# Hybrid conformer-convolution and chunked spatial-gating layer with gated per-token embedding

A Trainium2 kernel in Tile, and a series of changes to it. Each change is traced through the code, then its result is given.

Five `unit` calls each run 16 pairs of 128-row blocks through a 1024 by 1024 matrix product. `group` forms it from seven block products accumulated in the PSUM banks `A`, `B`, `D` and `E`, with every operand split into a high and a low part. Generators held in five `Background` queues (transposes, normalizations, convolution steps, weight loads and stores) are traced a few steps at a time by `between(i)`. SBUF tiles share fixed slot counts per tag, such as 7 for `big` and 14 for `w`, and DRAM scratch tiles carry results from one unit to the next. Semaphores come from the recorded accesses to each tile, so the order in which the code traces reads and writes fixes what waits for what.

## The reference

~~~python
import math
import jax, jax.numpy as jnp
from jax import lax
import numpy as np
D_MODEL = 1024
BATCH = 1
SEQ = 4096
DEPTH = 1
D_PLE = 256
D_MIX = D_MODEL
D_CONV = D_MIX // 2
D_SGU = D_MIX - D_CONV
CONV_GROUPS = 8
CONV_WIDTH = 31
N_SGU_HEADS = 8
SGU_HEAD_DIM = D_SGU // N_SGU_HEADS
CHUNK = 128
LN_EPS = 1e-5
ALPHA = (2 * DEPTH) ** 0.25
BETA = (8 * DEPTH) ** -0.25
D_IN = 3 * D_CONV + 3 * D_SGU
kernel_name = "hybrid_conformer_conv_chunked_sgu_deepnorm"
def _layer_norm(x, g, b):
    xf = x.astype(jnp.float32)
    mu = jnp.mean(xf, axis=-1, keepdims=True)
    var = jnp.mean(jnp.square(xf - mu), axis=-1, keepdims=True)
    y = (xf - mu) * lax.rsqrt(var + LN_EPS)
    return (y * g.astype(jnp.float32) + b.astype(jnp.float32)).astype(x.dtype)
def _causal_depthwise_conv(a, w, b):
    out = lax.conv_general_dilated(
        a, w[:, None, :].astype(a.dtype),
        window_strides=(1,),
        padding=[(CONV_WIDTH - 1, 0)],
        dimension_numbers=("NWC", "WIO", "NWC"),
        feature_group_count=a.shape[-1])
    return out + b
def _conformer_conv_branch(a_val, a_gate, a_z, conv_w, conv_b, ln_g, ln_b):
    a = a_val * jax.nn.sigmoid(a_gate)
    a = _causal_depthwise_conv(a, conv_w, conv_b)
    a = jax.nn.silu(_layer_norm(a, ln_g, ln_b))
    return a * jax.nn.silu(a_z)
def _chunked_sgu_branch(b_u, b_v, b_z, ln_g, ln_b, w_s, b_s):
    bsz, seq, _ = b_u.shape
    u = jax.nn.gelu(b_u, approximate=False)
    v = _layer_norm(jax.nn.gelu(b_v, approximate=False), ln_g, ln_b)
    vh = v.reshape(bsz, seq // CHUNK, CHUNK, N_SGU_HEADS, SGU_HEAD_DIM)
    mask = jnp.tril(jnp.ones((CHUNK, CHUNK), dtype=bool))
    w = jnp.where(mask[None], w_s, jnp.zeros((), w_s.dtype))
    sv = jnp.einsum("hts,bcshd->bcthd", w, vh)
    sv = sv + jnp.transpose(b_s)[None, None, :, :, None]
    sv = sv.reshape(bsz, seq, D_SGU)
    return (u * sv) * jax.nn.silu(b_z)
def setup_inputs(seed: int = 0) -> dict:
    key = jax.random.key(seed)
    ks = jax.random.split(key, 20)
    f32 = jnp.float32
    nrm = lambda k, shape, s: jax.random.normal(k, shape, f32) * s
    return {
        "x": nrm(ks[0], (BATCH, SEQ, D_MODEL), 1.0),
        "p": nrm(ks[1], (DEPTH, BATCH, SEQ, D_PLE), 1.0),
        "ln_emb_g": 1.0 + nrm(ks[2], (D_MODEL,), 0.02),
        "ln_emb_b": nrm(ks[3], (D_MODEL,), 0.02),
        "w_in": nrm(ks[4], (DEPTH, D_MODEL, D_IN), D_MODEL ** -0.5),
        "conv_w": nrm(ks[5], (DEPTH, CONV_WIDTH, D_CONV), CONV_WIDTH ** -0.5),
        "conv_b": nrm(ks[6], (DEPTH, D_CONV), 0.02),
        "conv_ln_g": 1.0 + nrm(ks[7], (DEPTH, D_CONV), 0.02),
        "conv_ln_b": nrm(ks[8], (DEPTH, D_CONV), 0.02),
        "sgu_ln_g": 1.0 + nrm(ks[9], (DEPTH, D_SGU), 0.02),
        "sgu_ln_b": nrm(ks[10], (DEPTH, D_SGU), 0.02),
        "w_s": nrm(ks[11], (DEPTH, N_SGU_HEADS, CHUNK, CHUNK), CHUNK ** -0.5),
        "b_s": 1.0 + nrm(ks[12], (DEPTH, N_SGU_HEADS, CHUNK), 0.02),
        "w_out": nrm(ks[13], (DEPTH, D_MIX, D_MODEL), BETA * D_MIX ** -0.5),
        "post_ln_g": 1.0 + nrm(ks[14], (DEPTH, D_MODEL), 0.02),
        "post_ln_b": nrm(ks[15], (DEPTH, D_MODEL), 0.02),
        "w_ple": nrm(ks[16], (DEPTH, D_PLE, D_MODEL), D_PLE ** -0.5),
        "w_ple_gate": nrm(ks[17], (DEPTH, D_MODEL, D_MODEL), D_MODEL ** -0.5),
        "b_ple_gate": nrm(ks[18], (DEPTH, D_MODEL), 0.02),
    }
def reference(x, p, ln_emb_g, ln_emb_b, w_in, conv_w, conv_b, conv_ln_g, conv_ln_b,
              sgu_ln_g, sgu_ln_b, w_s, b_s, w_out, post_ln_g, post_ln_b,
              w_ple, w_ple_gate, b_ple_gate):
    splits = [D_CONV, 2 * D_CONV, 3 * D_CONV, 3 * D_CONV + D_SGU, 3 * D_CONV + 2 * D_SGU]
    h = _layer_norm(x, ln_emb_g, ln_emb_b)
    for i in range(DEPTH):
        proj = jnp.einsum("bsd,de->bse", h, w_in[i])
        a_val, a_gate, a_z, b_u, b_v, b_z = jnp.split(proj, splits, axis=-1)
        y_a = _conformer_conv_branch(a_val, a_gate, a_z, conv_w[i], conv_b[i],
                                     conv_ln_g[i], conv_ln_b[i])
        y_b = _chunked_sgu_branch(b_u, b_v, b_z, sgu_ln_g[i], sgu_ln_b[i], w_s[i], b_s[i])
        y = jnp.concatenate([y_a, y_b], axis=-1)
        mix = jnp.einsum("bse,ed->bsd", y, w_out[i])
        h = _layer_norm(ALPHA * h + mix, post_ln_g[i], post_ln_b[i])
        pe = jnp.einsum("bsk,kd->bsd", p[i], w_ple[i])
        gate = jax.nn.sigmoid(jnp.einsum("bsd,de->bse", h, w_ple_gate[i]) + b_ple_gate[i])
        h = h + gate * pe
    return h
_first_inputs = setup_inputs
def setup_inputs(seed=0):
    import zlib
    import numpy as np
    out = dict(_first_inputs(seed))
    spreads = {}
    factors = {'ln_emb_g': 3.013,
     'ln_emb_b': 3.255,
     'conv_b': 8.0,
     'conv_ln_g': 8.0,
     'conv_ln_b': 8.0,
     'sgu_ln_g': 8.0,
     'sgu_ln_b': 8.0,
     'b_s': 8.0,
     'post_ln_g': 3.197,
     'post_ln_b': 3.19,
     'b_ple_gate': 8.0}
    for name, (base, spread) in spreads.items():
        noise = np.random.default_rng([zlib.crc32(name.encode()), seed]).standard_normal(out[name].shape)
        drawn = base * np.exp(spread * noise) if base else spread * noise
        out[name] = __import__('jax').numpy.asarray(drawn.astype(out[name].dtype))
    for name, factor in factors.items():
        out[name] = (out[name] * factor).astype(out[name].dtype)
    return out
_narrow_inputs = setup_inputs
def setup_inputs(seed=0):
    out = dict(_narrow_inputs(seed))
    wider = {'conv_ln_g': 11.63,
     'conv_ln_b': 12.0,
     'sgu_ln_g': 6.43,
     'sgu_ln_b': 6.14,
     'b_s': 4.39,
     'post_ln_g': 3.27,
     'post_ln_b': 3.26,
     'b_ple_gate': 9.54}
    for name, times in wider.items():
        mean = out[name].mean()
        out[name] = (mean + times * (out[name] - mean)).astype(out[name].dtype)
    return out
_drawn_inputs = setup_inputs
def setup_inputs(seed=0):
    import zlib
    import numpy as np
    out = dict(_drawn_inputs(seed))
    spreads = {}
    factors = {}
    for name, (base, spread) in spreads.items():
        noise = np.random.default_rng([zlib.crc32(name.encode()), seed]).standard_normal(out[name].shape)
        drawn = base * np.exp(spread * noise) if base else spread * noise
        out[name] = __import__('jax').numpy.asarray(drawn.astype(out[name].dtype))
    for name, factor in factors.items():
        out[name] = (out[name] * factor).astype(out[name].dtype)
    return out
~~~

## The kernel

This version passes the check below.

~~~python
from contextlib import ExitStack
import concourse.bass as bass
import concourse.tile as tile
from concourse import mybir
from concourse.masks import make_identity
from concourse._compat import with_exitstack
F32 = mybir.dt.float32
F32R = mybir.dt.float32r
AF = mybir.ActivationFunctionType
ALU = mybir.AluOpType
ADD, SUB, MUL = ALU.add, ALU.subtract, ALU.mult
PSUM = bass.MemoryType.PSUM
DRAM = bass.MemoryType.DRAM
P = 128
S = 4096
D = 1024
KT = D // P
TB = 512
NB = S // TB
C = 512
CT = C // P
W31 = 31
NE = 16
SB = 1024
NS = S // SB
HALO = NE - 1
NH = 8
HD = C // NH
NP = S // (2 * P)
EPS = 1e-5
ALPHA = 2.0 ** 0.25
ORDER = (1, 5, 6, 3, 7, 2, 4)
ROW = {1: 0, 2: 1, 3: 2, 4: 3, 5: 4, 6: 5, 7: 6}
class Background:
    def __init__(self):
        self.items = []
    def add(self, gen):
        self.items.append(gen)
    def step(self, n):
        while n > 0 and self.items:
            try:
                next(self.items[0])
                n -= 1
            except StopIteration:
                self.items.pop(0)
    def drain(self):
        while self.items:
            self.step(1)
@with_exitstack
def hybrid_layer_kernel(
    ctx: ExitStack,
    tc: tile.TileContext,
    x: bass.AP,
    pT: bass.AP,
    wq: bass.AP,
    wp: bass.AP,
    ws: bass.AP,
    cw: bass.AP,
    cb: bass.AP,
    erow: bass.AP,
    srow: bass.AP,
    crow: bass.AP,
    prow: bass.AP,
    grow: bass.AP,
    bsv: bass.AP,
    out: bass.AP,
):
    nc = tc.nc
    dma = nc.sync.dma_start
    act = nc.scalar.activation
    tt = nc.vector.tensor_tensor
    ptt = nc.gpsimd.tensor_tensor
    stt = nc.vector.scalar_tensor_tensor
    ID = AF.Identity
    const = ctx.enter_context(tc.tile_pool(name="const", bufs=1))
    dram = ctx.enter_context(tc.tile_pool(name="dram", bufs=1, space=DRAM))
    pool = ctx.enter_context(tc.tile_pool(name="pool", bufs=1))
    psum = ctx.enter_context(tc.tile_pool(name="psum", bufs=1, space=PSUM))
    def wtile(name):
        return pool.tile([P, 4, C], F32R, tag="w", name=name, bufs=14)
    def big(shape, name, dt=F32):
        return pool.tile(shape, dt, tag="big", name=name, bufs=7)
    def atile(name):
        return pool.tile([P, 4, P], F32R, tag="a", name=name, bufs=14)
    def utile(shape, name, dt=F32):
        return pool.tile(shape, dt, tag="u", name=name, bufs=7)
    def pbank(tag, name, bufs=1):
        return psum.tile([P, C], F32, tag=tag, name=name, bufs=bufs)
    def sbank(name):
        return pbank("S", name, 2)
    def quad(t):
        return t.rearrange("p (k x) -> p k x", k=4)
    def flat(t):
        return t.rearrange("p k x -> p (k x)")
    ident = const.tile([P, P], F32, name="ident")
    make_identity(nc, ident)
    nhalf = const.tile([P, 2], F32, name="nhalf")
    nc.gpsimd.memset(nhalf, -0.5)
    cw_sb = const.tile([P, CT, W31], F32, name="cw_sb")
    cs_sb = const.tile([P, CT, NE], F32, name="cs_sb")
    cb_sb = const.tile([P, CT], F32, name="cb_sb")
    bs_sb = const.tile([P, NH], F32, name="bs_sb")
    hT = [dram.tile([2, P, D], F32, name=f"hT{p}") for p in range(NP)]
    zT = [dram.tile([2, P, D], F32, name=f"zT{p}") for p in range(NP)]
    qD = [dram.tile([P, 7, C], F32, name=f"qD{p}") for p in range(NP)]
    aD = [dram.tile([CT, P, 2, SB // 2], F32, name=f"aD{b}") for b in range(NS)]
    cD = [dram.tile([CT, P, SB // P, 2, P // 2], F32, name=f"cD{b}") for b in range(NS)]
    uD = [dram.tile([4, P, C], F32, name=f"uD{b}") for b in range(NB)]
    ybD = [dram.tile([2, P, C], F32, name=f"ybD{p}") for p in range(NP)]
    azD = [dram.tile([2, P, C], F32, name=f"azD{p}") for p in range(NP)]
    twD = [None] + [dram.tile([7, P, 4, C], F32, name=f"twD{u}") for u in range(1, 5)]
    def pair(t):
        return t.rearrange("j p d -> p j d")
    def moments(halves, mv):
        st = pool.tile([P, 2, 6], F32, tag="st", name="st", bufs=4)
        for i, h in enumerate(halves):
            nc.vector.bn_stats(st[:, i, :], h)
        nc.vector.bn_aggr(mv, st[:, 0 : len(halves), :])
    def mvtile(n):
        t = pool.tile([P, 2, 2], F32, tag="mv", name="mv", bufs=6)
        return t[:, 0:n, :]
    def scale_bias(mv):
        n = mv.shape[1]
        nb = pool.tile([P, 2], F32, tag="nb", name="nb", bufs=6)
        nc.vector.tensor_scalar(mv[:, :, 1], mv[:, :, 1], EPS, None, op0=ADD)
        ptt(mv[:, :, 1], mv[:, :, 1], nhalf[:, 0:n], op=ALU.pow)
        for j in range(n):
            nc.gpsimd.tensor_scalar(
                nb[:, j : j + 1], mv[:, j, 0:1], mv[:, j, 1:2], -1.0, op0=MUL, op1=MUL
            )
        return nb
    def split_weight(stg):
        hi, lo = wtile("whi"), wtile("wlo")
        for c in range(2):
            cs = slice(2 * c, 2 * c + 2)
            act(hi[:, cs], stg[:, cs], ID)
            tt(lo[:, cs], stg[:, cs], hi[:, cs].bitcast(F32), op=SUB)
        return hi, lo
    def combos(u):
        for c in range(4):
            q = big([P, 4, C], "bq")
            for i in range(2):
                for j in range(2):
                    dma(q[:, 2 * i + j], wq[u, i, j][:, c])
            yield
            for n, k in ((1, 0), (2, 2), (3, 3)):
                dma(twD[u][ROW[n]][:, c], q[:, k])
            ptt(q[:, 0], q[:, 1], q[:, 0], op=SUB)
            dma(twD[u][ROW[5]][:, c], q[:, 0])
            yield
            ptt(q[:, 1], q[:, 3], q[:, 1], op=SUB)
            dma(twD[u][ROW[7]][:, c], q[:, 1])
            yield
            ptt(q[:, 3], q[:, 3], q[:, 0], op=SUB)
            dma(twD[u][ROW[6]][:, c], q[:, 3])
            yield
            ptt(q[:, 2], q[:, 2], q[:, 3], op=SUB)
            dma(twD[u][ROW[4]][:, c], q[:, 2])
            yield
    def first_operands(W):
        stg = {}
        for ij in ((0, 0), (0, 1), (1, 1), (1, 0)):
            stg[ij] = big([P, 4, C], "wst")
            for c in range(2):
                cs = slice(2 * c, 2 * c + 2)
                dma(stg[ij][:, cs], wq[0][ij][:, cs])
        b11, b12, b22, b21 = (stg[ij] for ij in ((0, 0), (0, 1), (1, 1), (1, 0)))
        def sub(dst, a, b):
            for c in range(2):
                cs = slice(2 * c, 2 * c + 2)
                tt(dst[:, cs], a[:, cs], b[:, cs], op=SUB)
        W[1] = split_weight(b11)
        sub(b11, b12, b11)
        W[5] = split_weight(b11)
        W[3] = split_weight(b22)
        sub(b12, b22, b12)
        sub(b22, b22, b11)
        W[6] = split_weight(b22)
        W[7] = split_weight(b12)
        W[2] = split_weight(b21)
        sub(b21, b21, b22)
        W[4] = split_weight(b21)
    def left(src, eng):
        hi, lo = atile("ahi"), atile("alo")
        act(hi, src, ID)
        eng.tensor_tensor(lo, src, hi.bitcast(F32), op=SUB)
        return hi, lo
    def left_kept(p, L):
        qa, qb = big([P, 4, C], "qa"), big([P, 3, C], "qb")
        dma(qa, qD[p][:, 0:4])
        dma(qb, qD[p][:, 4:7])
        yield
        for i, n in enumerate(ORDER):
            L[n] = left(quad((qa[:, i] if i < 4 else qb[:, i - 4])), nc.gpsimd)
            yield
    def rows_left(L, rows, keep=None):
        zq = big([P, 4, C], "zq") if keep is not None else None
        def put(n, src):
            if keep is not None:
                dma(keep[:, ORDER.index(n)], flat(src))
        def turn(n, j, half):
            tp = sbank("tp")
            for kk in range(4):
                k = 4 * half + kk
                nc.tensor.transpose(
                    out=tp[:, kk * P : (kk + 1) * P], in_=rows[:, j, k * P : (k + 1) * P],
                    identity=ident,
                )
            if keep is not None:
                act(zq[:, n], tp, ID)
            return quad(tp)
        t21 = turn(2, 1, 0)
        if keep is None:
            a21 = utile([P, 4, P], "a21")
            act(a21, t21, ID)
        else:
            a21 = quad(zq[:, 2])
        yield
        t22 = turn(3, 1, 1)
        s1 = utile([P, 4, P], "s1")
        tt(s1, t22, a21, op=ADD)
        put(5, s1)
        L[5] = left(s1, nc.gpsimd)
        yield
        L[4] = left(t22, nc.vector)
        yield
        t11 = turn(0, 0, 0)
        L[1] = left(t11, nc.vector)
        yield
        s2 = utile([P, 4, P], "s2")
        tt(s2, s1, t11, op=SUB)
        put(6, s2)
        L[6] = left(s2, nc.gpsimd)
        yield
        s3 = utile([P, 4, P], "s3")
        tt(s3, t11, a21, op=SUB)
        put(7, s3)
        L[7] = left(s3, nc.gpsimd)
        yield
        t12 = turn(1, 0, 1)
        s4 = utile([P, 4, P], "s4")
        tt(s4, t12, s2, op=SUB)
        put(3, s4)
        L[3] = left(s4, nc.gpsimd)
        yield
        L[2] = left(t12, nc.vector)
        if keep is not None:
            for n, i in ((1, 0), (2, 1), (4, 3)):
                put(n, quad(zq[:, i]))
        yield
    def product(ps, n, L, W, start):
        ah, al = L[n]
        wh, wl = W[n]
        kw = dict(skip_group_check=True)
        for k in range(4):
            nc.tensor.matmul(ps, lhsT=ah[:, k, :], rhs=wh[:, k, :], start=start and k == 0, stop=False, **kw)
            nc.tensor.matmul(ps, lhsT=ah[:, k, :], rhs=wl[:, k, :], start=False, stop=False, **kw)
            nc.tensor.matmul(ps, lhsT=al[:, k, :], rhs=wh[:, k, :], start=False, stop=k == 3, **kw)
    def open_banks():
        z = atile("zero")
        nc.gpsimd.memset(z.bitcast(F32), 0.0)
        for tag in ("A", "D"):
            nc.tensor.matmul(pbank(tag, "seed"), lhsT=z[:, 0, :], rhs=flat(z), start=True, stop=True)
    def group(L, W, add, to12, to22, between, scale=None):
        def plus(dst, ps, i):
            if add is None:
                act(dst, ps, ID)
            elif scale is None:
                tt(dst, ps, add[i], op=ADD)
            else:
                stt(dst, add[i], scale, ps, op0=MUL, op1=ADD)
        pb = pbank("B", "pb")
        pe = pbank("E", "pe")
        product(pb, 1, L, W, True)
        product(pe, 5, L, W, True)
        pa = pbank("A", "pa")
        plus(pa, pb, 0)
        s5 = utile([P, C], "s5")
        plus(s5, pe, 3)
        between(0)
        product(pb, 6, L, W, False)
        u2 = utile([P, C], "u2")
        plus(u2, pb, 1)
        between(1)
        product(pe, 3, L, W, False)
        tt(to12, pe, u2, op=ADD)
        between(2)
        product(pb, 7, L, W, False)
        pd = pbank("D", "pd")
        plus(pd, pb, 2)
        tt(to22, pb, s5, op=ADD)
        between(3)
        product(pa, 2, L, W, False)
        between(4)
        product(pd, 4, L, W, False)
        between(5)
        return pa, pd
    def conv(b, ct):
        n = SB // 2
        ca = pool.tile([P, 2, HALO + n], F32, tag="ca", name="ca", bufs=2)
        zy = pool.tile([P, HALO - 1 + n], F32, tag="zy", name="zy", bufs=1)
        if b == 0:
            nc.gpsimd.memset(ca[:, :, 0:HALO], 0.0)
        else:
            dma(ca[:, :, 0:HALO], aD[b - 1][ct][:, :, n - HALO :])
        dma(ca[:, :, HALO:], aD[b][ct])
        e, o = ca[:, 0], ca[:, 1]
        ptt(zy, e[:, 1:], o[:, 0 : HALO - 1 + n], op=SUB)
        ptt(e, e, o, op=SUB)
        even, odd = (pbank("acc", "acc", 2) for _ in range(2))
        for k in range(NE):
            w, src = cs_sb[:, ct, k : k + 1], o[:, k : k + n]
            if k == 0:
                nc.vector.tensor_scalar(even, src, w, cb_sb[:, ct : ct + 1], op0=MUL, op1=ADD)
            else:
                stt(even, src, w, even, op0=MUL, op1=ADD)
            yield
        for k in range(NE):
            if k < NE - 1:
                src = zy[:, k : k + n]
                dst = src if k == NE - 2 else odd
                stt(dst, src, cw_sb[:, ct, 2 * k + 1 : 2 * k + 2], odd if k else even, op0=MUL, op1=ADD)
                yield
            src = e[:, k : k + n]
            stt(
                src if k == NE - 1 else even, src, cw_sb[:, ct, 2 * k : 2 * k + 1], even,
                op0=MUL, op1=ADD,
            )
            yield
        for h, src in ((0, e[:, HALO:]), (1, zy[:, HALO - 1 :])):
            dma(cD[b][ct][:, :, h], src.rearrange("p (t m) -> p t m", m=P // 2))
        convolved.append((b, ct))
    convolved = []
    bg = Background()
    bg_x = Background()
    bg_w = Background()
    bg_conv = Background()
    bg_post = Background()
    def load_operands(u, W):
        for n in ORDER:
            stg = big([P, 4, C], "wst")
            dma(stg, twD[u][ROW[n]])
            W[n] = split_weight(stg)
            yield
    def broadcast(src, n, name, tile_of=big):
        t = tile_of([P, n, src.shape[-1]], name)
        for i in range(n):
            dma(t[:, i], src[i : i + 1, :].partition_broadcast(P))
        return t
    def unit(u, L, W, next_left, next_first, body, quota, conv_quota):
        for p in range(NP):
            Lnext, Wnext = {}, {}
            last = p + 1 == NP
            if not last:
                bg.add(next_left(p + 1, Lnext))
            elif next_first is not None:
                bg.add(next_first(Lnext))
                bg_w.drain()
                bg_w.add(load_operands(u + 1, Wnext))
            def between(i):
                bg.step(quota)
                bg_post.step(2)
                bg_x.step(1)
                if last and u + 1 < 5:
                    bg_w.step(2 if i == 5 else 1)
                else:
                    bg_w.step(1)
                bg_conv.step(conv_quota)
            body(p, L, W, between)
            bg.drain()
            bg_x.drain()
            if last:
                bg_w.drain()
                W = Wnext
            L = Lnext
        return L, W
    X = {}
    def load_x(p):
        X[p] = big([P, 2, D], "xr")
        for j in range(2):
            dma(X[p][:, j], x[(2 * p + j) * P : (2 * p + j + 1) * P, :])
    def h_rows(p, eng):
        r = X[p]
        mv = mvtile(2)
        for j in (1, 0):
            moments([r[:, j, 0:C], r[:, j, C:]], mv[:, j, :])
        yield
        nb = scale_bias(mv)
        for j in (1, 0):
            act(r[:, j], r[:, j], ID, scale=mv[:, j, 1:2], bias=nb[:, j : j + 1])
            eng.tensor_tensor(r[:, j], r[:, j], eb[:, 0], op=MUL)
            eng.tensor_tensor(r[:, j], r[:, j], eb[:, 1], op=ADD)
            dma(hT[p][j], r[:, j])
            yield
    load_x(0)
    W = {}
    eb = broadcast(erow, 2, "eb")
    for _ in h_rows(0, nc.vector):
        pass
    open_banks()
    L = {}
    for _ in rows_left(L, X.pop(0), qD[0]):
        pass
    first_operands(W)
    dma(cw_sb, cw)
    nc.vector.tensor_copy(cs_sb, cw_sb[:, :, 0::2])
    tt(cs_sb[:, :, 0 : NE - 1], cs_sb[:, :, 0 : NE - 1], cw_sb[:, :, 1::2], op=ADD)
    dma(cb_sb, cb)
    dma(bs_sb, bsv)
    load_x(1)
    for _ in h_rows(1, nc.vector):
        pass
    def left_a(p, L):
        return rows_left(L, X.pop(p), qD[p])
    def a_out(p, c):
        at = big([P, CT, 2, P], "at")
        for j in range(2):
            tp = sbank("ta")
            for ct in range(CT):
                nc.tensor.transpose(
                    out=tp[:, ct * P : (ct + 1) * P], in_=c[j][:, ct * P : (ct + 1) * P],
                    identity=ident,
                )
            act(
                at[:, :, :, j * 64 : (j + 1) * 64],
                tp.rearrange("p (c h m) -> p c h m", c=CT, h=2), ID,
            )
            yield
        t0 = (p % 4) * P
        for ct in range(CT):
            dma(aD[p // 4][ct][:, :, t0 : t0 + P], at[:, ct])
        if p % 4 == 3:
            for ct in range(CT):
                bg_conv.add(conv(p // 4, ct))
    def body_a(p, L, W, between):
        if p + 2 < NP:
            load_x(p + 2)
            bg_x.add(h_rows(p + 2, nc.gpsimd))
        if p == 3:
            bg_w.add(combos(1))
        c12, c22 = utile([P, C], "c12"), utile([P, C], "c22")
        pa, pd = group(L, W, None, c12, c22, between)
        for ps, c in ((pa, c12), (pd, c22)):
            act(c, c, AF.Sigmoid)
            tt(c, ps, c, op=MUL)
        bg_post.drain()
        bg_post.add(a_out(p, (c12, c22)))
    L, W = unit(0, L, W, left_a, lambda L: left_kept(0, L), body_a, 2, 2)
    bg_post.drain()
    sgb = [broadcast(srow[i : i + 1, :], 1, "sgb", utile) for i in range(2)]
    wsx = big([P, 2, NH, P], "wsx", F32R)
    wsf = big([P, NH, P], "wsf")
    dma(wsf, ws)
    for h in range(2):
        half = wsf[64 * h : 64 * (h + 1)].rearrange("p n (i m) -> p n i m", i=2)
        nc.gpsimd.affine_select(
            out=half, in_=half, pattern=[[0, NH], [1, 2], [2, 64]], compare_op=ALU.is_ge,
            fill=0.0, base=-h, channel_multiplier=-2,
        )
    act(wsx[:, 0], wsf, ID)
    tt(wsx[:, 1], wsf, wsx[:, 0].bitcast(F32), op=SUB)
    V = {}
    def mix(b, g4, vh, vl):
        for hp in range(NH // 2):
            sp = sbank("sp").rearrange("p (i t d) -> p i t d", i=2, t=4)
            for i in range(2):
                h = 2 * hp + i
                hc = slice(h * HD, (h + 1) * HD)
                nc.tensor.matmul(sp[:, i], lhsT=wsx[:, 0, h], rhs=vh[:, :, hc], start=True, stop=False)
                nc.tensor.matmul(sp[:, i], lhsT=wsx[:, 0, h], rhs=vl[:, :, hc], start=False, stop=False)
                nc.tensor.matmul(sp[:, i], lhsT=wsx[:, 1, h], rhs=vh[:, :, hc], start=False, stop=True)
            for i in range(2):
                h = 2 * hp + i
                hc = slice(h * HD, (h + 1) * HD)
                stt(g4[:, :, hc], sp[:, i], bs_sb[:, h : h + 1], g4[:, :, hc], op0=ADD, op1=MUL)
            yield
        dma(pair(uD[b]), g4)
    def body_b(p, L, W, between):
        if p == 1:
            bg_w.add(combos(2))
        if p % 2 == 0:
            V["h"], V["l"] = big([P, 4, C], "vh", F32R), big([P, 4, C], "vl", F32R)
        c12, c22 = utile([P, C], "v1"), utile([P, C], "v2")
        def norm_v(j, v):
            i = 2 * (p % 2) + j
            act(v, v, AF.Gelu)
            mv = mvtile(1)
            moments([v], mv[:, 0, :])
            nb = scale_bias(mv)
            act(v, v, ID, scale=mv[:, 0, 1:2], bias=nb[:, 0:1])
            ptt(v, v, sgb[0][:, 0], op=MUL)
            ptt(v, v, sgb[1][:, 0], op=ADD)
            act(V["h"][:, i], v, ID)
            ptt(V["l"][:, i], v, V["h"][:, i].bitcast(F32), op=SUB)
        def between_b(i):
            if i == 2:
                norm_v(0, c12)
            elif i == 3:
                norm_v(1, c22)
            between(i)
        pa, pd = group(L, W, None, c12, c22, between_b)
        bg_post.drain()
        if p % 2 == 0:
            V["g"] = big([P, 4, C], "g4")
        for j, ps in ((0, pa), (1, pd)):
            act(V["g"][:, 2 * (p % 2) + j], ps, AF.Gelu)
        if p % 2 == 1:
            bg_post.add(mix(p // 2, V["g"], V["h"], V["l"]))
    L, W = unit(1, L, W, left_kept, lambda L: left_kept(0, L), body_b, 2, 3)
    bg_post.drain()
    def body_c(p, L, W, between):
        if p == 1:
            bg_w.add(combos(3))
        us = big([P, 2, C], "us")
        dma(us, pair(uD[p // 2][2 * (p % 2) : 2 * (p % 2) + 2]))
        az = big([P, 2, C], "az")
        pa, pd = group(L, W, None, az[:, 0], az[:, 1], between)
        act(az, az, AF.Silu)
        dma(pair(azD[p]), az)
        for j, ps in ((0, pa), (1, pd)):
            zz = utile([P, C], "zz")
            act(zz, ps, AF.Silu)
            ptt(us[:, j], us[:, j], zz, op=MUL)
        dma(pair(ybD[p]), us)
    Y, CZ, H = {}, {}, {}
    def load_y(p):
        b, q = p // 4, p % 4
        while (b, CT - 1) not in convolved:
            bg_conv.step(1)
        cz = big([P, 2, 2, C], "cz")
        dma(
            flat(cz[:, 0]).rearrange("p (c x) -> p c x", c=CT),
            cD[b][:, :, 2 * q : 2 * q + 2].rearrange("c p j h m -> p c (j h m)"),
        )
        dma(cz[:, 1], pair(azD[p]))
        CZ[p] = cz
        Y[p] = big([P, 2, D], "y")
        dma(Y[p][:, :, C:], pair(ybD[p]))
    def y_rows(p):
        load_y(p)
        yield
        cz, y = CZ.pop(p), Y[p]
        cc = flat(cz[:, 0]).rearrange("p (c j x) -> p c j x", c=CT, j=2)
        for j in (1, 0):
            tp = sbank("tc")
            for ct in range(CT):
                nc.tensor.transpose(
                    out=tp[:, ct * P : (ct + 1) * P],
                    in_=cc[:, ct, j],
                    identity=ident,
                )
            mv = mvtile(1)
            moments([tp], mv[:, 0, :])
            nb = scale_bias(mv)
            ya = y[:, j, 0:C]
            act(ya, tp, ID, scale=mv[:, 0, 1:2], bias=nb[:, 0:1])
            yield
            ptt(ya, ya, cgb[0][:, 0], op=MUL)
            ptt(ya, ya, cgb[1][:, 0], op=ADD)
            act(ya, ya, AF.Silu)
            ptt(ya, ya, cz[:, 1, j], op=MUL)
            yield
    def left_y(p, L):
        return rows_left(L, Y.pop(p))
    def load_h(p):
        H[p] = big([P, 2, D], "hr")
        dma(H[p], pair(hT[p]))
    def first_y(L):
        for _ in y_rows(0):
            yield
        yield from left_y(0, L)
        load_h(0)
    cgb = []
    def first_y_(L):
        for i in range(2):
            cgb.append(broadcast(crow[i : i + 1, :], 1, "cgb", utile))
        yield from first_y(L)
    L, W = unit(2, L, W, left_kept, first_y_, body_c, 2, 3)
    for _ in y_rows(1):
        pass
    def body_d(p, L, W, between):
        if p == 1:
            bg_w.add(combos(4))
        h = H.pop(p)
        if p + 1 < NP:
            load_h(p + 1)
        if p + 2 < NP:
            bg_x.add(y_rows(p + 2))
        z = big([P, 2, D], "z")
        pa, pd = group(
            L, W, [h[:, 0, 0:C], h[:, 0, C:], h[:, 1, 0:C], h[:, 1, C:]],
            z[:, 0, C:], z[:, 1, C:], between, scale=ALPHA,
        )
        for j, ps in ((0, pa), (1, pd)):
            mv = mvtile(1)
            moments([ps, z[:, j, C:]], mv[:, 0, :])
            nb = scale_bias(mv)
            for dst, src in ((z[:, j, 0:C], ps), (z[:, j, C:], z[:, j, C:])):
                act(dst, src, ID, scale=mv[:, 0, 1:2], bias=nb[:, 0:1])
            dma(zT[p][j], z[:, j])
    Z = {}
    def load_z(p):
        Z[p] = big([P, 2, D], "zr")
        dma(Z[p], pair(zT[p]))
    def z_rows(p):
        load_z(p)
        yield
        for j in (1, 0):
            ptt(Z[p][:, j], Z[p][:, j], pb_[0][:, 0], op=MUL)
            ptt(Z[p][:, j], Z[p][:, j], pb_[0][:, 1], op=ADD)
            yield
    pb_ = []
    def first_z(L):
        pb_.append(broadcast(prow, 2, "prow"))
        yield from z_rows(0)
        yield from rows_left(L, Z[0])
    L, W = unit(3, L, W, left_y, first_z, body_d, 2, 2)
    wp_hi, wp_lo = big([P, 2, D], "wph", F32R), big([P, 2, D], "wpl", F32R)
    wps = big([P, 2, D], "wps")
    dma(wps, wp.rearrange("k p e -> p k e"))
    for k in range(2):
        act(wp_hi[:, k], wps[:, k], ID)
        tt(wp_lo[:, k], wps[:, k], wp_hi[:, k].bitcast(F32), op=SUB)
    gb = broadcast(grow, 1, "gb")[:, 0]
    for _ in z_rows(1):
        pass
    def left_z(p, L):
        return rows_left(L, Z[p])
    def body_e(p, L, W, between):
        rows = Z.pop(p)
        if p + 2 < NP:
            bg_x.add(z_rows(p + 2))
        pf = utile([P, 2, 256], "pf")
        dma(pf, pT[p])
        ph, pl = utile([P, 2, 256], "ph", F32R), utile([P, 2, 256], "pl", F32R)
        act(ph, pf, ID)
        tt(pl, pf, ph.bitcast(F32), op=SUB)
        c12, c22 = utile([P, C], "c12"), utile([P, C], "c22")
        def gate(j, half, src):
            cs = slice(half * C, (half + 1) * C)
            sg = src if half else utile([P, C], "sg")
            act(sg, src, AF.Sigmoid)
            pp = sbank("pp")
            ts = slice(j * P, (j + 1) * P)
            for k in range(2):
                for l, r in ((ph, wp_hi), (ph, wp_lo), (pl, wp_hi)):
                    nc.tensor.matmul(
                        pp, lhsT=l[:, k, ts], rhs=r[:, k, cs],
                        start=k == 0 and l is ph and r is wp_hi, stop=k == 1 and l is pl,
                    )
            tt(sg, pp, sg, op=MUL)
            tt(rows[:, j, cs], rows[:, j, cs], sg, op=ADD)
            dma(out[2 * p + j][:, cs], rows[:, j, cs])
        def between_e(i):
            if i == 3:
                gate(0, 1, c12)
            elif i == 4:
                gate(1, 1, c22)
            between(i)
        pa, pd = group(L, W, [gb[:, 0:C], gb[:, C:]] * 2, c12, c22, between_e)
        gate(0, 0, pa)
        gate(1, 0, pd)
    unit(4, L, W, left_z, None, body_e, 2, 0)
_OUT = (S // P, P, D)
def kernel(**inputs):
    import numpy as np
    import concourse.bacc as _bacc
    import concourse.tile as _tile
    from concourse import mybir as _mybir
    from concourse.bass_utils import run_bass_kernel_spmd as _run
    g = {k: np.asarray(v) for k, v in inputs.items()}
    w_in = g["w_in"][0]
    def cols(*offsets):
        return np.concatenate([w_in[:, o * C : (o + 1) * C] for o in offsets], axis=1)
    def quarters(w):
        return w.reshape(2, 4, P, 2, C).transpose(0, 3, 2, 1, 4)
    def per_part(v, n):
        return v.reshape(n, P).T
    def even_first(v, n):
        k = v.shape[n] // P
        s = v.shape[:n] + (k, P // 2, 2) + v.shape[n + 1 :]
        return v.reshape(s).swapaxes(n + 1, n + 2).reshape(v.shape)
    units = [cols(0, 1), cols(3, 4), cols(5, 2), g["w_out"][0], g["w_ple_gate"][0]]
    arrays = {
        "x": even_first(g["x"].reshape(S, D), 0),
        "pT": even_first(g["p"].reshape(S, 2 * P), 0).reshape(NP, 256, 2, P).transpose(0, 3, 2, 1),
        "wq": np.stack([quarters(w) for w in units]),
        "wp": g["w_ple"][0].reshape(2, P, D),
        "ws": even_first(even_first(g["w_s"][0].transpose(2, 0, 1), 0), 2),
        "cw": g["conv_w"][0].T.reshape(CT, P, W31).transpose(1, 0, 2),
        "cb": per_part(g["conv_b"][0], CT),
        "erow": np.stack([g["ln_emb_g"], g["ln_emb_b"]]),
        "srow": np.stack([g["sgu_ln_g"][0], g["sgu_ln_b"][0]]),
        "crow": np.stack([g["conv_ln_g"][0], g["conv_ln_b"][0]]),
        "prow": np.stack([g["post_ln_g"][0], g["post_ln_b"][0]]),
        "grow": g["b_ple_gate"][:1],
        "bsv": even_first(g["b_s"][0].T, 0),
    }
    nc = _bacc.Bacc(
        "TRN2", target_bir_lowering=False, num_devices=1, dynamic_dma_scratch_size=512
    )
    feed, args = {}, []
    for name, a in arrays.items():
        a = np.ascontiguousarray(a)
        feed[f"in_{name}"] = a
        args.append(
            nc.dram_tensor(f"in_{name}", a.shape, _mybir.dt.from_np(a.dtype), kind="ExternalInput").ap()
        )
    args.append(nc.dram_tensor("out_0", _OUT, _mybir.dt.float32, kind="ExternalOutput").ap())
    with _tile.TileContext(nc, schedule_with_timeline_sim=True) as tc:
        hybrid_layer_kernel(tc, *args)
    r = _run(nc, [feed], core_ids=[0])
    o = r.results[0]["out_0"].reshape(S // P, 2, P // 2, D)
    return o.swapaxes(1, 2).reshape(1, S, D)
~~~

## The check

Each version is built for the chip and then run in the instruction-level simulator with its race detector on. The run must end, and the outputs must be finite and agree with the reference within bounds. A version can fail by a data race (a PSUM bank conflict among them), a semaphore race, a deadlock, NaN or inf, wrong values, a read of memory that it has not written, or a refusal by the build. The simulator fills memory that was never written with NaN and refuses most reads of bytes that still belong to an earlier tile. Tile gives a tile its slot at its first write; tiles of one tag take their slots in the order in which the code first writes them, while other ready work may be reordered; a deadlock over slots is found when the kernel is built.

## Change 1, to the kernel above

~~~diff
--- before.py
+++ after.py
@@ -575,9 +575,21 @@
         for i in range(2):
             cgb.append(broadcast(crow[i : i + 1, :], 1, "cgb", utile))
         yield from first_y(L)
-    L, W = unit(2, L, W, left_kept, first_y_, body_c, 2, 3)
+    L, W = unit(2, L, W, left_kept, first_y_, body_c, 2, 10)
     for _ in y_rows(1):
         pass
+    def z_out(p, z):
+        mv = mvtile(2)
+        for j in range(2):
+            moments([z[:, j, 0:C], z[:, j, C:]], mv[:, j, :])
+            yield
+        nb = scale_bias(mv)
+        yield
+        yield
+        for j in range(2):
+            act(z[:, j], z[:, j], ID, scale=mv[:, j, 1:2], bias=nb[:, j : j + 1])
+            dma(zT[p][j], z[:, j])
+            yield
     def body_d(p, L, W, between):
         if p == 1:
             bg_w.add(combos(4))
@@ -592,12 +604,9 @@
             z[:, 0, C:], z[:, 1, C:], between, scale=ALPHA,
         )
         for j, ps in ((0, pa), (1, pd)):
-            mv = mvtile(1)
-            moments([ps, z[:, j, C:]], mv[:, 0, :])
-            nb = scale_bias(mv)
-            for dst, src in ((z[:, j, 0:C], ps), (z[:, j, C:], z[:, j, C:])):
-                act(dst, src, ID, scale=mv[:, 0, 1:2], bias=nb[:, 0:1])
-            dma(zT[p][j], z[:, j])
+            act(z[:, j, 0:C], ps, ID)
+        bg_post.drain()
+        bg_post.add(z_out(p, z))
     Z = {}
     def load_z(p):
         Z[p] = big([P, 2, D], "zr")
~~~

The change raises unit 2's `conv_quota` from 3 to 10 and makes `body_d` copy `pa` and `pd` into `z`, leaving normalization and the `zT` store to a `z_out` generator on `bg_post`. Two things are to be checked: whether the last `z`, still pending when unit 3 ends, gives back its `big` slot without a circular wait, and whether every `zT[p]` store is traced before `load_z(p)`.

`z_out` has six steps, and `bg_post.step(2)` takes them in `between(0)` to `between(2)` of the following pair. For pair 15 that is pair 0 of unit 4. There `big` holds `prow`, `gb`, `wph`, `wpl`, `Z[0]`, `Z[1]` and the old `z`, seven of seven, and `load_z(2)` in `between(0)` must wait for a slot. The remaining `z_out` steps use `z`, `mv`, `nb` and `zT[15]`, none of which depends on `Z[2]`, so they go ahead and free the slot.

Pairs 1 to 3 of unit 3 have the same shape. Two `hr`, two `y`, `cz`, `bq` and the previous `z` fill seven slots when the new `z` is first written. The previous `z` still owes one `act` and one store per row block, and neither reads the new one.

The stores to `zT[0]` through `zT[14]` are traced in unit 3, one pair later than their own. `load_z(0)` comes in pair 15, `load_z(1)` after the unit, and `load_z(p + 2)` in `body_e(p)`. `zT[15]` is stored in pair 0 of unit 4 and loaded in pair 13, so every load depends on its recorded store.

Verdict: it passes the check.

Result: the version passed the check.

## Change 2, to the kernel above

~~~diff
--- before.py
+++ after.py
@@ -445,7 +445,7 @@
             tt(c, ps, c, op=MUL)
         bg_post.drain()
         bg_post.add(a_out(p, (c12, c22)))
-    L, W = unit(0, L, W, left_a, lambda L: left_kept(0, L), body_a, 2, 2)
+    L, W = unit(0, L, W, left_a, lambda L: left_kept(0, L), body_a, 2, 6)
     bg_post.drain()
     sgb = [broadcast(srow[i : i + 1, :], 1, "sgb", utile) for i in range(2)]
     wsx = big([P, 2, NH, P], "wsx", F32R)
@@ -488,8 +488,8 @@
             moments([v], mv[:, 0, :])
             nb = scale_bias(mv)
             act(v, v, ID, scale=mv[:, 0, 1:2], bias=nb[:, 0:1])
-            ptt(v, v, sgb[0][:, 0], op=MUL)
-            ptt(v, v, sgb[1][:, 0], op=ADD)
+            tt(v, v, sgb[0][:, 0], op=MUL)
+            tt(v, v, sgb[1][:, 0], op=ADD)
             act(V["h"][:, i], v, ID)
             ptt(V["l"][:, i], v, V["h"][:, i].bitcast(F32), op=SUB)
         def between_b(i):
~~~

The change raises unit 0's `conv_quota` from 2 to 6 and moves `norm_v`'s multiply by `sgb[0]` and add of `sgb[1]` from GpSimd to the Vector engine. Two things are to be checked: whether each `conv(b, ct)` is traced only after the `aD` stores it reads, with `ca`, `zy` and `acc` slots released in order, and whether `v` stays ordered between its ScalarE and Vector accesses.

`a_out(p)` stores 128 columns into each `aD[p // 4][ct]` at `t0 = (p % 4) * P`, so four pairs fill the 512 columns of a block. Only when `p % 4 == 3`, after those stores, does `bg_conv.add(conv(p // 4, ct))` run. A quota of 6 limits `next` calls and cannot start a generator that is absent. The halo comes from `aD[b - 1]`, which was stored earlier.

`Background.step` advances only `items[0]`, so a `conv` begins after its predecessor's `cD` stores are traced. The first writes to its `ca`, `zy` and two `acc` tiles therefore wait only on earlier work.

`c12` is written before `between_b(2)` and `c22` before `between_b(3)`. `norm_v` then touches `v` by ScalarE, Vector, ScalarE, two Vector `tt`, ScalarE and GpSimd. The Trainium skill, "VectorE: DVE Perf Modes", says that the pipeline drain alone does not protect a same-engine read after write. Every one of these accesses is recorded on the one tile, so each dependence among them is given the wait it needs, the one between the two `tt` included.

Verdict: it passes the check.

Result: the version passed the check.

## Change 3, on top of change 1

~~~diff
--- before.py
+++ after.py
@@ -157,13 +157,15 @@
             ptt(q[:, 2], q[:, 2], q[:, 3], op=SUB)
             dma(twD[u][ROW[4]][:, c], q[:, 2])
             yield
-    def first_operands(W):
+    def load_first():
         stg = {}
         for ij in ((0, 0), (0, 1), (1, 1), (1, 0)):
             stg[ij] = big([P, 4, C], "wst")
             for c in range(2):
                 cs = slice(2 * c, 2 * c + 2)
                 dma(stg[ij][:, cs], wq[0][ij][:, cs])
+        return stg
+    def first_operands(W, stg):
         b11, b12, b22, b21 = (stg[ij] for ij in ((0, 0), (0, 1), (1, 1), (1, 0)))
         def sub(dst, a, b):
             for c in range(2):
@@ -261,6 +263,7 @@
         nc.gpsimd.memset(z.bitcast(F32), 0.0)
         for tag in ("A", "D"):
             nc.tensor.matmul(pbank(tag, "seed"), lhsT=z[:, 0, :], rhs=flat(z), start=True, stop=True)
+    anchor = []
     def group(L, W, add, to12, to22, between, scale=None):
         def plus(dst, ps, i):
             if add is None:
@@ -283,12 +286,12 @@
         plus(u2, pb, 1)
         between(1)
         product(pe, 3, L, W, False)
-        tt(to12, pe, u2, op=ADD)
+        anchor[:] = [tt(to12, pe, u2, op=ADD)]
         between(2)
         product(pb, 7, L, W, False)
         pd = pbank("D", "pd")
         plus(pd, pb, 2)
-        tt(to22, pb, s5, op=ADD)
+        anchor[:] = [tt(to22, pb, s5, op=ADD)]
         between(3)
         product(pa, 2, L, W, False)
         between(4)
@@ -365,7 +368,9 @@
                     bg_w.step(2 if i == 5 else 1)
                 else:
                     bg_w.step(1)
-                bg_conv.step(conv_quota)
+                if i in (2, 3):
+                    with tc.issue_after(anchor[0].ins):
+                        bg_conv.step(conv_quota)
             body(p, L, W, between)
             bg.drain()
             bg_x.drain()
@@ -395,13 +400,14 @@
     load_x(0)
     W = {}
     eb = broadcast(erow, 2, "eb")
+    stg = load_first()
     for _ in h_rows(0, nc.vector):
         pass
     open_banks()
     L = {}
     for _ in rows_left(L, X.pop(0), qD[0]):
         pass
-    first_operands(W)
+    first_operands(W, stg)
     dma(cw_sb, cw)
     nc.vector.tensor_copy(cs_sb, cw_sb[:, :, 0::2])
     tt(cs_sb[:, :, 0 : NE - 1], cs_sb[:, :, 0 : NE - 1], cw_sb[:, :, 1::2], op=ADD)
@@ -445,7 +451,7 @@
             tt(c, ps, c, op=MUL)
         bg_post.drain()
         bg_post.add(a_out(p, (c12, c22)))
-    L, W = unit(0, L, W, left_a, lambda L: left_kept(0, L), body_a, 2, 2)
+    L, W = unit(0, L, W, left_a, lambda L: left_kept(0, L), body_a, 2, 6)
     bg_post.drain()
     sgb = [broadcast(srow[i : i + 1, :], 1, "sgb", utile) for i in range(2)]
     wsx = big([P, 2, NH, P], "wsx", F32R)
@@ -488,8 +494,8 @@
             moments([v], mv[:, 0, :])
             nb = scale_bias(mv)
             act(v, v, ID, scale=mv[:, 0, 1:2], bias=nb[:, 0:1])
-            ptt(v, v, sgb[0][:, 0], op=MUL)
-            ptt(v, v, sgb[1][:, 0], op=ADD)
+            tt(v, v, sgb[0][:, 0], op=MUL)
+            tt(v, v, sgb[1][:, 0], op=ADD)
             act(V["h"][:, i], v, ID)
             ptt(V["l"][:, i], v, V["h"][:, i].bitcast(F32), op=SUB)
         def between_b(i):
@@ -506,7 +512,7 @@
             act(V["g"][:, 2 * (p % 2) + j], ps, AF.Gelu)
         if p % 2 == 1:
             bg_post.add(mix(p // 2, V["g"], V["h"], V["l"]))
-    L, W = unit(1, L, W, left_kept, lambda L: left_kept(0, L), body_b, 2, 3)
+    L, W = unit(1, L, W, left_kept, lambda L: left_kept(0, L), body_b, 2, 6)
     bg_post.drain()
     def body_c(p, L, W, between):
         if p == 1:
@@ -549,11 +555,16 @@
                     in_=cc[:, ct, j],
                     identity=ident,
                 )
-            mv = mvtile(1)
-            moments([tp], mv[:, 0, :])
-            nb = scale_bias(mv)
+            act(y[:, j, 0:C], tp, ID)
+        yield
+        mv = mvtile(2)
+        for j in (1, 0):
+            moments([y[:, j, 0:C]], mv[:, j, :])
+        nb = scale_bias(mv)
+        yield
+        for j in (1, 0):
             ya = y[:, j, 0:C]
-            act(ya, tp, ID, scale=mv[:, 0, 1:2], bias=nb[:, 0:1])
+            act(ya, ya, ID, scale=mv[:, j, 1:2], bias=nb[:, j : j + 1])
             yield
             ptt(ya, ya, cgb[0][:, 0], op=MUL)
             ptt(ya, ya, cgb[1][:, 0], op=ADD)
~~~

The change loads the first weights earlier, has `between` step `conv` only at two points, under `tc.issue_after`, alters conv quotas, moves `norm_v`'s affine to Vector, and has `y_rows` copy `tp` into `y` before normalizing. Two things are to be checked: whether four early `wst` tiles leave `big` slots for `eb`, `xr` and `zq`, and whether the `anchor` edges form no cycle with slot waits or `load_y`'s forced `conv` steps.

The prologue first writes `big` tiles in this order: `xr` by `load_x(0)`, `eb`, four `wst` in `load_first`, then `zq` inside `rows_left`. That is 1 + 1 + 4 + 1 = 7, the slot count of the tag. `h_rows` works in place and `open_banks` takes an `a` tile. `first_operands(W, stg)` creates only 14 `w` tiles. `load_x(1)` follows the last reads of `xr`, `zq` and all `wst`, so it finds free slots.

The anchors are `tt(to12, pe, u2, op=ADD)` and `tt(to22, pb, s5, op=ADD)`, traced just before `between(2)` and `between(3)`. `tc.issue_after` ties only the Vector instructions that the block traces, and every edge runs from an earlier instruction to a later one.

`conv` holds `ca`, `zy` and `acc`; an anchor needs none of these. In unit 3 the first anchor may wait for the previous `z`, whose `act` and store need no `conv`. The steps forced by `load_y` run from `bg_x` or `bg`, outside the block, and continue work tied only to earlier anchors. No path leads back.

Verdict: it passes the check.

Result: the version passed the check.

## Change 4, on top of change 3

~~~diff
--- before.py
+++ after.py
@@ -629,19 +629,21 @@
             ptt(Z[p][:, j], Z[p][:, j], pb_[0][:, 0], op=MUL)
             ptt(Z[p][:, j], Z[p][:, j], pb_[0][:, 1], op=ADD)
             yield
-    pb_ = []
+    pb_, last_const = [], []
     def first_z(L):
         pb_.append(broadcast(prow, 2, "prow"))
+        last_const.append(broadcast(grow, 1, "gb")[:, 0])
         yield from z_rows(0)
         yield from rows_left(L, Z[0])
-    L, W = unit(3, L, W, left_y, first_z, body_d, 2, 2)
+    L, W = unit(3, L, W, left_y, first_z, body_d, 2, 5)
+    bg_post.drain()
     wp_hi, wp_lo = big([P, 2, D], "wph", F32R), big([P, 2, D], "wpl", F32R)
     wps = big([P, 2, D], "wps")
     dma(wps, wp.rearrange("k p e -> p k e"))
     for k in range(2):
         act(wp_hi[:, k], wps[:, k], ID)
         tt(wp_lo[:, k], wps[:, k], wp_hi[:, k].bitcast(F32), op=SUB)
-    gb = broadcast(grow, 1, "gb")[:, 0]
+    gb = last_const[0]
     for _ in z_rows(1):
         pass
     def left_z(p, L):
~~~

The change broadcasts `gb` inside `first_z` rather than after unit 3, raises unit 3's `conv_quota` from 2 to 5, and drains `bg_post` after that unit. Two things are to be checked: whether the seven `big` slots, with `gb` held through unit 3's last pair beside `prow`, `zr`, `hr`, `z` and `wst`, admit an order without deadlock, and whether the last `z_out` frees its `z` before `wph`, `wpl` and `wps` need slots.

In unit 3's pair 15, `big` starts with `H[15]` and the `z` of pair 14. The first step of `first_z` adds `prow`, `gb` and `Z[0]`, which makes five. `load_operands` adds one `wst` per step and reads it for the last time in the same step, so the count touches six and returns to five. The new `z` is first written after `between(1)` and makes six. In `between(2)`, `bg_post` traces the old `z`'s last store before `bg_w` loads the next `wst`, and the count is six again. `H[15]` ends with `plus(pd, pb, 2)`. Seven slots admit this order as traced. `conv` uses no `big` tile, so a quota of 5 changes none of these counts.

`body_d(15)` leaves `z_out(15)` in `bg_post`, and the added `bg_post.drain()` traces its moments, scaling and both stores. Only `prow`, `gb` and `Z[0]` then remain. `wps`, `wph` and `wpl` bring the count to six. `wps` ends with the second `tt`, and `Z[1]` makes six again. `Z[2]` takes the seventh slot in unit 4, without waiting on any `z`.

Verdict: it passes the check.

Result: the version passed the check.

## Change 5, to the kernel above

~~~diff
--- before.py
+++ after.py
@@ -83,7 +83,7 @@
     def atile(name):
         return pool.tile([P, 4, P], F32R, tag="a", name=name, bufs=14)
     def utile(shape, name, dt=F32):
-        return pool.tile(shape, dt, tag="u", name=name, bufs=7)
+        return pool.tile(shape, dt, tag="u", name=name, bufs=8)
     def pbank(tag, name, bufs=1):
         return psum.tile([P, C], F32, tag=tag, name=name, bufs=bufs)
     def sbank(name):
~~~

The change raises the buffer count of the `u` tag in `utile` from 7 to 8. Two things are to be checked: whether the per-partition total of `const` and `pool`, with one more slot sized to the largest `u` tile, fits in SBUF beside the DMA scratch, and whether the long-lived `sgb` and `cgb` tiles and the transient `u` tiles still take and release slots in a workable order.

`utile` creates tiles `[P, C]`, `[P, 1, C]`, `[P, 4, P]` and `[P, 2, 256]`, all 2,048 bytes per partition, so eight slots of `u` take 16,384. The other tags of `pool` are `w` at 14 × 8,192 = 114,688, `big` at 7 × 8,192 = 57,344 and `a` at 14 × 2,048 = 28,672. With rounding to 32 bytes, `ca` takes 2 × 4,224 = 8,448, `zy` 2,112, and `st`, `mv` and `nb` together 640. The sum is 228,288 bytes.

A partition has 224 KiB, or 229,376 bytes. `const` takes 1,376 of them: `ident` 512, `cw_sb` 512, `cs_sb` 256 and three tiles of 32. The 228,000 left are too few, and `dynamic_dma_scratch_size=512` reduces them to at most 227,488. The pool exceeds that by 800 bytes.

The slot order is not at fault. In unit 1 the two `sgb` live beside `v1`, `v2`, `s5` and `u2`, which is six. In unit 3 the two `cgb` live beside `s5`, `u2`, `a21` and `s1`, also six. The build stops earlier, when `pool` is placed.

Verdict: the build refuses it.

Result: the version was refused by the build.

~~~text
ValueError: Not enough space for pool "pool" with 222.9375 kb per partition, max_allocated=0 in MemoryType.SB. There was 222 kb per partition left
  Pool allocated at kernel.py:77
  line 711, in kernel: hybrid_layer_kernel(tc, *args)
~~~

## Change 6, on top of change 3

~~~diff
--- before.py
+++ after.py
@@ -586,21 +586,9 @@
         for i in range(2):
             cgb.append(broadcast(crow[i : i + 1, :], 1, "cgb", utile))
         yield from first_y(L)
-    L, W = unit(2, L, W, left_kept, first_y_, body_c, 2, 10)
+    L, W = unit(2, L, W, left_kept, first_y_, body_c, 2, 3)
     for _ in y_rows(1):
         pass
-    def z_out(p, z):
-        mv = mvtile(2)
-        for j in range(2):
-            moments([z[:, j, 0:C], z[:, j, C:]], mv[:, j, :])
-            yield
-        nb = scale_bias(mv)
-        yield
-        yield
-        for j in range(2):
-            act(z[:, j], z[:, j], ID, scale=mv[:, j, 1:2], bias=nb[:, j : j + 1])
-            dma(zT[p][j], z[:, j])
-            yield
     def body_d(p, L, W, between):
         if p == 1:
             bg_w.add(combos(4))
@@ -615,9 +603,12 @@
             z[:, 0, C:], z[:, 1, C:], between, scale=ALPHA,
         )
         for j, ps in ((0, pa), (1, pd)):
-            act(z[:, j, 0:C], ps, ID)
-        bg_post.drain()
-        bg_post.add(z_out(p, z))
+            mv = mvtile(1)
+            moments([ps, z[:, j, C:]], mv[:, 0, :])
+            nb = scale_bias(mv)
+            for dst, src in ((z[:, j, 0:C], ps), (z[:, j, C:], z[:, j, C:])):
+                act(dst, src, ID, scale=mv[:, 0, 1:2], bias=nb[:, 0:1])
+            dma(zT[p][j], z[:, j])
     Z = {}
     def load_z(p):
         Z[p] = big([P, 2, D], "zr")
@@ -629,19 +620,21 @@
             ptt(Z[p][:, j], Z[p][:, j], pb_[0][:, 0], op=MUL)
             ptt(Z[p][:, j], Z[p][:, j], pb_[0][:, 1], op=ADD)
             yield
-    pb_ = []
+    pb_, last_const = [], []
     def first_z(L):
         pb_.append(broadcast(prow, 2, "prow"))
+        last_const.append(broadcast(grow, 1, "gb")[:, 0])
         yield from z_rows(0)
         yield from rows_left(L, Z[0])
-    L, W = unit(3, L, W, left_y, first_z, body_d, 2, 2)
+    L, W = unit(3, L, W, left_y, first_z, body_d, 2, 5)
+    bg_post.drain()
     wp_hi, wp_lo = big([P, 2, D], "wph", F32R), big([P, 2, D], "wpl", F32R)
     wps = big([P, 2, D], "wps")
     dma(wps, wp.rearrange("k p e -> p k e"))
     for k in range(2):
         act(wp_hi[:, k], wps[:, k], ID)
         tt(wp_lo[:, k], wps[:, k], wp_hi[:, k].bitcast(F32), op=SUB)
-    gb = broadcast(grow, 1, "gb")[:, 0]
+    gb = last_const[0]
     for _ in z_rows(1):
         pass
     def left_z(p, L):
~~~

The change restores `body_d`'s inline normalization and unit 2's quota of 3, broadcasts `gb` inside `first_z`, and raises unit 3's quota to 5 with a `bg_post.drain()` after it. Two things are to be checked: whether `gb`, held through unit 3's last pair, leaves enough `big` slots for `prow`, `zr`, `hr`, `z` and `wst`, and whether `load_y` finishes every needed `conv` before reading `cD`.

With normalization inline, a pair's `z` has its last store traced before the next pair begins. Pair 15 of unit 3 therefore starts with `H[15]` alone in `big`. `first_z` adds `prow`, `gb` and `Z[0]`, the new `z` makes five, and one `wst` at a time makes six of seven. Afterwards `prow`, `gb` and `Z[0]` stand beside `wps`, `wph` and `wpl`, again six. `wps` ends before `Z[1]` is loaded, and `Z[2]` takes the seventh slot.

A `conv` yields 47 times. Stepped only at `i in (2, 3)`, the queue gets 144 steps in unit 0 from pair 4 on, 192 in unit 1 and 96 in unit 2: 432 in all. Blocks 0 and 1 need 376. At pair 6 of unit 3 the total is 492, while block 2 needs 564. There `load_y(8)` loops on `while (b, CT - 1) not in convolved` and steps the rest; block 3 is treated alike at `load_y(12)`.

The queue is first-in first-out, so `(b, 3)` enters `convolved` after every `cD[b]` store is traced. The Trainium skill, "DMA: Bandwidth & Descriptors", requires a semaphore wait between such DMAs, and the recorded `cD` dependency supplies it.

Verdict: it passes the check.

Result: the version passed the check.
